# A change to a kernel

A Trainium2 kernel in raw Bass. Each change is traced through the code before it is run; then its result is given, and at the end why.

## The inputs

From the reference program:

~~~python
D_MODEL = 1024
BATCH = 1
SEQ = 256
DEPTH = 2
HEAD_DIM = 64
N_HEADS = D_MODEL // HEAD_DIM
D_MIX = N_HEADS * HEAD_DIM
H_A = N_HEADS // 2
H_B = N_HEADS - H_A
H_C = N_HEADS // 2
H_D = N_HEADS - H_C
D_FF = 256 * ((8 * D_MODEL + 3 * 256 - 1) // (3 * 256))
FFN_RES_WEIGHT = 0.5
Q_BLOCK = 128
MOBA_BLOCK = 256
MOBA_TOPK = 3
MOBA_Q_BLOCK = 64
DILATED_BRANCHES = ((128, 1), (512, 4), (2048, 16))
ROPE_THETA = 10000.0
RMS_EPS = 1e-6
N_EVEN = (DEPTH + 1) // 2
N_ODD = DEPTH // 2
DEPTH_2 = 1
NORM_EPS = 1e-6
PLE_DIM = 256
RW_HEADS = 8
RW_HEAD_DIM = 64
RW_WIDTH = RW_HEADS * RW_HEAD_DIM
RW_DECAY_LORA = 64
RW_ICLR_LORA = 64
RW_GATE_LORA = 128
RW_GN_EPS = 64e-5
RW_COLS = 3 * RW_WIDTH + 2 * RW_DECAY_LORA + 2 * RW_ICLR_LORA + RW_GATE_LORA
MLA_HEADS = 8
MLA_NOPE_DIM = 64
MLA_ROPE_DIM = 32
MLA_V_DIM = 64
MLA_QK_DIM = MLA_NOPE_DIM + MLA_ROPE_DIM
MLA_Q_RANK = 256
MLA_KV_RANK = 128
MLA_COLS = MLA_Q_RANK + MLA_KV_RANK + MLA_ROPE_DIM
N_BRANCHES = 2
def setup_inputs(seed=0):
    out = dict(first_inputs(seed))
    for name, value in second_inputs(seed + 1).items():
        if name != "x":
            out[name + "_2"] = value
    return out
def setup_inputs(seed=0):
    import zlib
    import numpy as np
    out = dict(_drawn_inputs(seed))
    spreads = {}
    factors = {'norm_ffn1': 2.891,
     'g_q_b': 7.936,
     'g_k_b': 8.0,
     'b_f': 3.716,
     'g_q_c': 6.557,
     'g_k_c': 6.888,
     'g_q_d': 8.0,
     'g_k_d': 8.0,
     'norm_ffn2': 3.442,
     'rw_w2_2': 64.0,
     'rw_a0_2': 3.967,
     'rw_k_k_2': 28.072,
     'rw_k_a_2': 8.646,
     'rw_gn_w_2': 26.584,
     'rw_gn_b_2': 64.0,
     'mla_g_qa_2': 8.0,
     'mla_g_kva_2': 5.497,
     'g_ple_2': 63.96,
     'rw_r_k_2': 5.367,
     'g_ffn_2': 8.0,
     'peer_u_2': 2.873}
    for name, (base, spread) in spreads.items():
        noise = np.random.default_rng([zlib.crc32(name.encode()), seed]).standard_normal(out[name].shape)
        drawn = base * np.exp(spread * noise) if base else spread * noise
        out[name] = __import__('jax').numpy.asarray(drawn.astype(out[name].dtype))
    for name, factor in factors.items():
        out[name] = (out[name] * factor).astype(out[name].dtype)
    return out
~~~

## The kernel

This version passes the check below. Parts that the changes do not touch are left out, as marked.

~~~python
from contextlib import ExitStack
import concourse.bass as bass
import numpy as np
from concourse import mybir
F32 = mybir.dt.float32
U32 = mybir.dt.uint32
F32R = mybir.dt.float32r
I32 = mybir.dt.int32
ACT = mybir.ActivationFunctionType
ALU = mybir.AluOpType
AX = mybir.AxisListType
P = 128
T = 256
# ... lines 14 to 99 left out
    for name, at in VEC.items():
# ... lines 101 to 108 left out
def build(nc, A, out):
    ctx = ExitStack()
    with ctx:
        sb = lambda name, shape, dt=F32: ctx.enter_context(nc.sbuf_tensor(name + "_sb", shape, dt))
        sem = lambda name: ctx.enter_context(nc.semaphore(name))
# ... lines 114 to 118 left out
        RING = 6
# ... lines 120 to 130 left out
        bank = [ctx.enter_context(nc.psum_tensor(f"bank{b}", [P, 512], F32)) for b in range(8)]
        def view(at, *shape, dt=None):
            n = int(np.prod(shape))
            assert at + n <= ARENA
            v = arena[:, at : at + n]
            if dt is not None:
                v = v.bitcast(dt)
            names = "abcde"[: len(shape)]
            if len(shape) == 1:
                return v
            return v.rearrange(f"p ({' '.join(names)}) -> p {' '.join(names)}", **{n_: s for n_, s in zip(names[1:], shape[1:])})
# ... lines 142 to 145 left out
        loaded_x, loaded_c, loaded_v = sem("loaded_x"), sem("loaded_c"), sem("loaded_v")
        slot_loaded = [sem(f"slot{i}_loaded") for i in range(RING)]
        slot_free = sem("slot_free")
        sq_ready, xn_ready = sem("sq_ready"), sem("xn_ready")
# ... lines 150 to 157 stand in the diff
            if name not in named:
                named[name] = sem(name)
            return named[name]
        SCALE = {0: 0.125, 1: 0.125, 2: 96.0 ** -0.5}
        fast = lambda name, shape, at_: nc.alloc_sbuf_tensor_at(name + "_sb", shape, F32R, offset=at_)
        hi_ready, split_ready, pair_used = sem("hi_ready"), sem("split_ready"), sem("pair_used")
        xh_ready, hraw_ready, hh_ready = sem("xh_ready"), sem("hraw_ready"), sem("hh_ready")
# ... lines 165 to 194 left out
        def place(kind, g):
            if (kind, g) in (("down", 0), ("up", 1)):
                return 3 if kind == "down" else 4
# ... lines 198 to 204 stand in the diff
            fill_of[label] = (b, fills[b])
        def fill_begin(pe, label):
            b, n = fill_of[label]
            if n > 1:
                pe.wait_ge(free[b], n - 1)
            return bank[b]
        def fill_end(ins, label):
            ins.then_inc(full[fill_of[label][0]], 1)
        def take(eng, label):
            b, n = fill_of[label]
            eng.wait_ge(full[b], n)
            return bank[b]
        def give(ins, label):
            ins.then_inc(free[fill_of[label][0]], 1)
        def filled(eng, label):
            b, n = fill_of[label]
            eng.wait_ge(full[b], n)
        def emptied(eng, label):
            b, n = fill_of[label]
            eng.wait_ge(free[b], n)
# ... lines 225 to 227 left out
            def link(self, eng, ins):
                ins.then_inc(self.s, 1)
                self.n += 1
                eng.wait_ge(self.s, self.n)
        at = {}
# ... lines 233 to 237 left out
            at["ffn", 2 * l + 1] = k; k += 3 * GROUPS
        at["rope"] = k; k += 1
# ... lines 240 to 247 stand in the diff
        at["pg"] = k; k += 4
        split_at = [(at[phase], {"ffn": FFN_SLOTS, "qkv": QKV_SLOTS, "in2": IN2_SLOTS - IN2_FIRST if phase[1] else IN2_FIRST}[phase[0]])
# ... lines 250 to 256 left out
        slot = lambda k, *shape: ring[:, k % RING, 0 : int(np.prod(shape))].rearrange("p (k n) -> p k n", k=shape[0])
        ffn_w = [
            (A["ffn1_w_gate"][0], A["ffn1_w_up"][0], A["ffn1_w_down"][0]),
            (A["ffn2_w_gate"][0], A["ffn2_w_up"][0], A["ffn2_w_down"][0]),
            (A["ffn1_w_gate"][1], A["ffn1_w_up"][1], A["ffn1_w_down"][1]),
            (A["ffn2_w_gate"][1], A["ffn2_w_up"][1], A["ffn2_w_down"][1]),
# ... lines 263 to 265 left out
        rows = lambda w: w.rearrange("(k p) n -> p k n", p=P)
# ... lines 267 to 275 left out
        MIXT = [view(12064 + 256 * j, 256) for j in range(2)]
# ... lines 277 to 294 left out
        PAIRS = {0: (4, 5, 6, 7), 1: (4, 5, 6, 7, 0, 1, 2, 3), 2: (0, 1, 2, 3)}
# ... lines 296 to 335 left out
        def plan_soft(l, n):
            for t in range(n + 4):
# ... lines 338 to 344 left out
                if t >= 4:
                    plan(("mt", l, t - 4), 7)
        US = view(0, 15, T)
        GATES = view(3840, 16, T)
        YM = view(7936, 4, T)
        YR = view(8960, 4, T)
# ... lines 351 to 354 left out
        KR = view(14624, T)
        CQN = view(14880, 2, T)
        CKVN = view(15392, T)
        QM = view(3840, 8, T)
# ... lines 359 to 363 left out
        MIXM = [view(18720 + 256 * j, 256) for j in range(2)]
# ... lines 365 to 397 left out
        LORA = [view(8960, 512), view(9472, 512), view(8448, 512)]
        MG = view(9984, 8, T)
# ... lines 400 to 405 stand in the diff
        ACC = [view(6144, D), view(2048, D)]
        SCR = view(7168, 2, P)
# ... lines 408 to 474 left out
        for pair in range(2):
            for d in range(2):
                plan(("lw", d, pair), 2 * d + pair)
        for pair in range(2):
            for d in range(2):
                plan(("la", d, pair), 4 * (1 - d) + pair)
        for pair in range(2):
            plan(("lg", pair), 2 + pair)
# ... lines 483 to 494 left out
        for w in range(4):
# ... lines 496 to 500 left out
            for l in range(7):
                for u in range(4):
                    plan(("W", w, l, u), u)
# ... lines 504 to 509 stand in the diff
                    for u in range(4 if w < 2 else 0):
                        plan(("bkt", 4 * WAVES[w][0] + u), 4 + u)
# ... lines 512 to 517 left out
                    plan(("ST", w, u), 4 + u)
        for j in range(2):
            plan(("gmean", j), j)
# ... lines 521 to 527 stand in the diff
        for m in range(4):
            plan(("y", 2, m), m)
        plan_norm(7)
# ... lines 531 to 554 left out
        def _(sp):
            def fetch(k, dst, src, i=0, wait=True):
                if wait and k >= RING:
                    who, n = freed(k - RING)
                    sp.wait_ge(who, n + RING * i)
                sp.dma_start(dst, src).then_inc(slot_loaded[k % RING], 16)
            def ffn(f):
                gate, up, down = ffn_w[f]
                def part(kind, g, i=0):
                    k = at["ffn", f] + place(kind, g)
                    n0 = i * 512 + g * 256
                    if kind == "down":
                        fetch(k, slot(k, 2, D), down[bass.ds(n0, 256), :].rearrange("(k p) n -> p k n", p=P), i)
                    else:
                        fetch(k, slot(k, KC, 256), rows(gate if kind == "gate" else up)[:, :, bass.ds(n0, 256)], i)
# ... lines 570 to 583 left out
            def square(k0, w, n):
                for s in range(n):
                    fetch(k0 + s, slot(k0 + s, KC, 256), rows(w)[:, :, s * 256 : (s + 1) * 256])
            sp.wait_ge(loaded_x, 16)
            for l, w_in in ((0, A["w_in_ab"][0]), (1, A["w_in_cd"][0])):
                ffn(2 * l)
                for s in range(QKV_SLOTS):
                    n0 = 2 * D + 256 * s if s < 4 else QK_STEPS[s - 4] * P
                    fetch(at["qkv", l] + s, slot(at["qkv", l] + s, KC, 256), rows(w_in)[:, :, n0 : n0 + 256])
                square(at["wo", l], A["w_out"][l], 4)
                ffn(2 * l + 1)
            w2 = A["w_in_2"][0]
            fetch(at["rope"], slot(at["rope"], KC, 32), rows(w2)[:, :, 2304:2336])
            def in2(i):
                k, n0 = in2_slot(i), 256 * IN2_ORDER[i]
                fetch(k, slot(k, KC, 256), rows(w2)[:, :, n0 : n0 + 256])
            for i in range(IN2_FIRST):
                in2(i)
            k = at["mla"]
            fetch(k, slot(k, 2, 768), rows(A["mla_w_qup_2"][0]))
# ... lines 604 to 616 stand in the diff
            fetch(k, slot(k, 2, 1024), rows(A["w_ple_proj_2"][0]))
            square(at["pg"], A["w_ple_gate_2"][0], 4)
            for tb in range(2):
                for m in range(4):
                    sp.wait_ge(S("tail_xn"), KC * tail_step(9, tb) + 2 * m + 2)
                    sp.dma_start(rows(out)[:, 2 * m : 2 * m + 2, tokens_of(tb)], xn[:, 2 * m : 2 * m + 2, tokens_of(tb)])\
# ... lines 623 to 625 left out
        def _(pe):
            owed = [0]
            owed_pairs = [0]
            def mm(dst, lhsT, rhs, start, stop_, loose=False):
                return pe.matmul(dst, lhsT, rhs, start=start, stop=stop_, skip_group_check=loose)
# ... lines 631 to 634 left out
            def release(ins):
                assert not (owed[0] and owed_pairs[0])
                for n, who in ((owed, slot_free), (owed_pairs, pair_used)):
                    if n[0]:
                        ins.then_inc(who, n[0])
                        n[0] = 0
            def have(k, i=0):
                pe.wait_ge(slot_loaded[k % RING], 16 * (k // RING + 1) + 16 * i)
            def norm(n):
                dst = fill_begin(pe, ("ssq", n))
                for k in range(KC):
# ... lines 646 to 648 left out
                    if k == 0:
                        release(ins)
                fill_end(ins, ("ssq", n))
            def ffn(f, n):
                base, base_s = CHUNKS * f, SPLIT0["ffn", f]
                def gate_up(c, i):
                    b, s, g = bank[4 + c % 2], c % 2, c // 2
                    if c >= 2:
                        pe.wait_ge(scaled, base + c - 1 + 4 * i)
                    for j, kind in enumerate(("gate", "up")):
# ... lines 659 to 663 left out
                        for kk in range(KC):
# ... lines 665 to 668 left out
                            if c == 0 and j + kk == 0:
                                release(first)
# ... lines 671 to 709 left out
            def out_product(l, n_wait, src, order=range(KC)):
# ... lines 711 to 732 left out
            def soft_scores(l, i):
                pair = PAIRS[l][i]
# ... lines 735 to 781 left out
            def soft_mixed(l, i):
                b = fill_begin(pe, ("mt", l, i))
                emptied(pe, ("ov", l, i))
                src = (MIXM if l == 2 else MIXT)[i % 2]
# ... lines 786 to 840 left out
            def layer(l):
# ... lines 842 to 883 left out
                if l == 1:
                    b = fill_begin(pe, ("forget", 1))
                    pe.wait_ge(S("wf_loaded"), 16)
                    for kk in range(KC):
                        ins = mm(b[0:8, 0:T], WF[:, kk, :], xh[:, kk, :].bitcast(F32), kk == 0, False)
                        if kk == 0:
                            release(ins)
# ... lines 891 to 895 left out
                if l == 0:
# ... lines 897 to 899 left out
                    out_product(l, lambda kk: emptied(pe, ("o", 0, kk) if kk < 4 else ("mt", 0, kk - 4)), MIX)
                else:
                    soft(1, 8)
                    out_product(l, lambda kk: emptied(pe, ("mt", 1, (kk + 4) % 8)), MIX, PAIRS[1])
            def second_in():
                def rope_key():
                    have(at["rope"])
                    w = slot(at["rope"], KC, 32)
                    b = fill_begin(pe, ("u", 18))
                    for kk in range(KC):
                        pe.wait_ge(xn_ready, KC * 6 + kk + 1)
                        ins = mm(b[64:96, 0:T], w[:, kk, :], xn[:, kk, :], kk == 0, kk == KC - 1)
                        if kk == 0:
                            release(ins)
                    fill_end(ins, ("u", 18))
                    owed[0] += 1
                def chunks(i):
                    pe.wait_ge(split_ready, SPLIT0["in2", 0] + i + 1)
                    w = [part.rearrange("p (k n) -> p k n", k=KC) for part in (in2_hi(i), in2_lo(i))]
                    for half in range(2):
# ... lines 920 to 922 left out
                        for kk in range(KC):
# ... lines 924 to 927 left out
                            if kk == 0:
                                release(first)
# ... lines 930 to 941 left out
                lora()
                chunks(8)
# ... lines 944 to 950 stand in the diff
                for kk in range(KC):
                    ins = mm(b[:, 0:T], slot(k, KC, 256)[:, kk, (m % 2) * P : (m % 2 + 1) * P], xn[:, kk, :], kk == 0, kk == KC - 1)
                    if kk == 0:
                        release(ins)
                fill_end(ins, ("gate", m))
                owed[0] += m % 2
            def gates(first, last):
                for m in range(first, last):
                    gate(m)
            def latent_squares():
                pe.wait_ge(S("csq_ready"), 2)
                b = fill_begin(pe, ("mssq", 0))
                release(mm(b[:, 0:T], C("ones", P), TMPM[:, 0, :], True, False))
# ... lines 964 to 966 left out
            def queries_keys():
                kq = at["mla"]
                wq, wkv = slot(kq, 2, 768), slot(kq + 1, 1, 1024)
                have(kq)
                pe.wait_ge(S("cn_ready"), 3)
                for h in range(8):
                    b = fill_begin(pe, ("mq", h))
                    for kk in range(2):
                        ins = mm(b[0:96, 0:T], wq[:, kk, h * 96 : h * 96 + 96], CQN[:, kk, :], kk == 0, kk == 1)
                        if h + kk == 0:
                            release(ins)
                    fill_end(ins, ("mq", h))
                owed[0] += 1
                have(kq + 1)
# ... lines 981 to 983 left out
            def turns():
                for j in range(5):
                    b = fill_begin(pe, ("mrot", j))
                    if j < 4:
                        emptied(pe, ("mq", 2 * j))
                        emptied(pe, ("mq", 2 * j + 1))
                        src = QM[64:96, 2 * j : 2 * j + 2, :].rearrange("p a b -> p (a b)")
                    else:
                        emptied(pe, ("u", 18))
                        src = KR[64:96, :]
                    for n0 in range(0, 512 if j < 4 else T, T):
                        ins = mm(b[64:96, n0 : n0 + T], C("turn_mla", 32)[64:96, :], src[:, n0 : n0 + T], True, True)
                        if j + n0 == 0:
                            release(ins)
                    fill_end(ins, ("mrot", j))
            def lora():
# ... lines 1000 to 1002 left out
                for j, name in enumerate(("lw", "la")):
                    for pair in range(2):
                        b = [fill_begin(pe, (name, d, pair)) for d in range(2)]
                        for half in range(2):
                            cols = slice((2 * pair + half) * P, (2 * pair + half + 1) * P)
                            for d in range(2):
                                ps = slice(64 * d, 64 * d + 64)
                                ins = mm(b[d][:, half * T : (half + 1) * T], LORA[j][ps, cols], US[ps, 12 + j, :], True, True)
                                if j + pair + half + d == 0:
                                    release(ins)
                                if half:
                                    fill_end(ins, (name, d, pair))
                for pair in range(2):
                    b = fill_begin(pe, ("lg", pair))
                    for half in range(2):
                        hp = 2 * pair + half
                        ins = mm(b[:, half * T : (half + 1) * T], LORA[2][:, hp * P : (hp + 1) * P], US[:, 14, :], True, True)
                    fill_end(ins, ("lg", pair))
            def key_squares():
                for j in range(2):
                    b = fill_begin(pe, ("kkss", j))
                    pe.wait_ge(S("kksq_ready"), 1)
                    for i in range(2):
                        ins = mm(b[:, i * T : (i + 1) * T], C("heads", P), KQ[:, 2 * j + i, :], True, True)
                        if j + i == 0:
                            release(ins)
                    fill_end(ins, ("kkss", j))
            def values():
                wkv = slot(at["mla"] + 1, 1, 1024)
# ... lines 1032 to 1035 left out
                owed[0] += 1
            def latent():
                pe.wait_ge(S("mrope_ready"), 2)
# ... lines 1039 to 1044 stand in the diff
                    pe.wait_ge(S("shifted"), 3)
                    b = fill_begin(pe, ("vtm", j))
                    for i in range(2):
                        ins = pe.transpose(b[:, i * P : (i + 1) * P], US[:, 8 + 2 * half + i, c * P : (c + 1) * P], ident)
                        if j + i == 0:
                            release(ins)
                    fill_end(ins, ("vtm", j))
                gates(0, 6)
                pe.wait_ge(S("bonus_in_ready"), 1)
                for j in range(2):
# ... lines 1055 to 1063 stand in the diff
                            ps = slice(64 * e, 64 * e + 64)
                            b = fill_begin(pe, ("gram", w, u, e))
                            ar = AR[ps, j, c, :, :].rearrange("p a b -> p (a b)")
# ... lines 1067 to 1070 left out
                    for l in range(7):
# ... lines 1072 to 1110 left out
                        for u in range(4):
                            b = fill_begin(pe, ("TT", w, l, u))
                            emptied(pe, ("W", w, l, u))
                            for e in range(2):
# ... lines 1115 to 1117 left out
                                for ps in HALF:
                                    mm(b[ps, HALF[e]], TNTT[u][ps, 1, e, :], WW[u][ps, e, :], True, True)
# ... lines 1120 to 1125 stand in the diff
                        emptied(pe, ("TT", w, 6, u))
                        for e in range(2):
# ... lines 1128 to 1152 left out
                for name in ("gmean", "gvar"):
                    if name == "gvar":
                        gate(15)
                    for j in range(2):
# ... lines 1157 to 1161 left out
                            pe.wait_ge(S("ysq_ready"), 1)
                        src = YR if name == "gmean" else sq
# ... lines 1164 to 1186 stand in the diff
                    b = fill_begin(pe, ("sc", h))
                    emptied(pe, ("pq", 2 * h))
# ... lines 1189 to 1194 left out
                def query(m):
                    h, c = m // 2, m % 2
                    k = at["wq"] + h
                    if c == 0:
                        have(k)
                    b = fill_begin(pe, ("pq", m))
                    for kk in range(KC):
                        if m == 0:
                            pe.wait_ge(xn_ready, KC * 7 + kk + 1)
                        ins = mm(b[:, 0:T], slot(k, KC, 256)[:, kk, c * P : (c + 1) * P], xn[:, kk, :], kk == 0, kk == KC - 1)
                        if kk == 0:
                            release(ins)
                    fill_end(ins, ("pq", m))
                    if c == 1:
                        owed[0] += 1
                        scores(h)
                def tokens():
                    for j in range(4):
                        b = fill_begin(pe, ("htok", j))
                        for i in range(4):
                            ins = pe.transpose(b[:, i * P : (i + 1) * P], xn[:, 4 * (j % 2) + i, (j // 2) * P : (j // 2 + 1) * P], ident)
                            if j + i == 0:
                                release(ins)
                        fill_end(ins, ("htok", j))
                def projection(first):
                    k = at["pp"]
                    if first == 0:
                        have(k)
                        pe.wait_ge(S("p_loaded"), 16)
                    for m in range(first, first + 4):
                        b = fill_begin(pe, ("pp", m))
                        for kk in range(2):
                            ins = mm(b[:, 0:T], slot(k, 2, 1024)[:, kk, m * P : (m + 1) * P], PIN[:, kk, :], kk == 0, kk == 1)
                            if m + kk == first:
                                release(ins)
                        fill_end(ins, ("pp", m))
                    owed[0] += first == 4
# ... lines 1232 to 1310 left out
        def _(act):
            chain = Chain(act_done)
            act.dma_start(xT[:, :, :], rows(A["xT"])).then_inc(loaded_x, 16)
            act.dma_start(con[:, 0:NFIRST], A["con"][:, 0:NFIRST]).then_inc(loaded_c, 16)
            act.dma_start(vec[:, :], A["vec"]).then_inc(loaded_v, 16)
# ... lines 1316 to 1318 left out
            def high(f, kind, g, i=0):
# ... lines 1320 to 1324 left out
                act.activation(whi(f, kind, g), ring[:, k % RING, :], ACT.Copy).then_inc(hi_ready, 1)
            def high_qkv(l, s):
# ... lines 1327 to 1330 left out
                act.activation(qhi(s), ring[:, k % RING, :], ACT.Copy).then_inc(hi_ready, 1)
            def high_in2(s):
# ... lines 1333 to 1336 left out
                act.activation(in2_hi(s), ring[:, k % RING, :], ACT.Copy).then_inc(hi_ready, 1)
            def norm(n):
# ... lines 1339 to 1344 left out
                if n <= 5:
                    name, c0 = norm_g[n]
                    for m in range(4):
                        residual_done(act, n, [m])
                        for k in (2 * m, 2 * m + 1):
                            act.activation(xh[:, k, :], xT[:, k, :], ACT.Copy, scale=V(name, c0 + k)).then_inc(xh_ready, 1)
# ... lines 1351 to 1358 left out
            def root(n):
                if n == 6:
                    high_in2(0)
                src = take(act, ("ssq", n))
# ... lines 1363 to 1365 left out
            def ffn(f, n):
# ... lines 1367 to 1373 left out
                def chunk(c, i=0):
# ... lines 1375 to 1378 left out
                    act.activation(HH[:, c % 2, :], h, ACT.Copy).then_inc(hh_ready, 1)
                    for kind, g in splits_after(c):
                        high(f, kind, g, i)
                    if c == 2 and f == 0:
                        act.dma_start(con[:, NFIRST:NCON], A["con"][:, NFIRST:NCON]).then_inc(S("masks_loaded"), 16)
                        act.dma_start(WF, rows(A["w_in_cd"][0])[:, :, 3 * D : 3 * D + 8]).then_inc(S("wf_loaded"), 16)
                        act.dma_start(small[0:8, 40:41], A["b_f"].rearrange("a n -> n a")).then_inc(S("bf_loaded"), 16)
# ... lines 1386 to 1398 left out
            def soft_exp(l, i):
                for e in range(2):
                    j = (2 * i + e) % 6
                    if l == 2:
                        act.wait_ge(S("max_ready"), 2 * i + e + 1)
                        src, dst = take(act, ("s", l, i, e)), PR2[j]
# ... lines 1405 to 1428 left out
            def stick_keep(p):
                zl = [ZL[2 * (p % 2) + e] for e in range(2)]
                for e in range(2):
                    act.wait_ge(S("z_ready"), 2 * p + e + 1)
                    act.activation(zl[e], bank[fill_of["z", 0, p, e][0]][:, 0:384], ACT.Abs).then_inc(S("abs_ready"), 1)
# ... lines 1434 to 1489 left out
            def second_in():
                for k in range(KC):
                    act.wait_ge(xn_ready, KC * 6 + k + 1)
                    act.activation(x2h[:, k, :], xn[:, k, :], ACT.Copy).then_inc(S("x2h_ready"), 1)
                high_in2(1)
                act.dma_start(LORA[0], A["rw_w2_2"][0].rearrange("d l n -> (d l) n")).then_inc(S("lora_loaded"), 16)
                act.dma_start(LORA[1], A["rw_a2_2"][0].rearrange("d l n -> (d l) n")).then_inc(S("lora_loaded"), 16)
                act.dma_start(LORA[2], A["rw_g2_2"][0]).then_inc(S("lora_loaded"), 16)
# ... lines 1498 to 1530 left out
                for h in range(8):
                    b = take(act, ("mq", h))
                    give(act.activation(QM[0:96, h, :], b[0:96, 0:T], ACT.Copy), ("mq", h))
                for h in range(8):
                    b = take(act, ("mk", h))
                    give(act.activation(KM[0:64, h, :], b[0:64, 0:T], ACT.Copy), ("mk", h))
# ... lines 1537 to 1546 left out
                for name, to in (("lw", None), ("la", RATE)):
                    for pair in range(2):
                        for d in range(2):
                            b = take(act, (name, d, pair))
                            for half in range(2):
                                j, cols = 4 * d + 2 * pair + half, b[:, half * T : (half + 1) * T]
# ... lines 1553 to 1557 left out
                            give(ins, (name, d, pair))
                for pair in range(2):
                    b = take(act, ("lg", pair))
                    give(act.activation(G2[pair][:, :, :], b[:, 0:512].rearrange("p (a t) -> p a t", a=2), ACT.Copy), ("lg", pair))
                chunks(8)
                act.preload_act_table_set("natural_log_exp_and_others")
                for j in range(2):
                    b = take(act, ("mv", j))
                    give(act.activation(VM[:, j, :, 0:HD], b[:, 0:512].rearrange("p (a c) -> p a c", a=8), ACT.Copy), ("mv", j))
            def gates(ms):
                for m in ms:
                    b = take(act, ("gate", m))
                    give(act.activation(GATES[:, m, :], b[:, 0:T], ACT.Copy), ("gate", m))
            def latent():
# ... lines 1572 to 1577 left out
                def factors(d):
                    if d == 0:
                        act.wait_ge(S("rest_ready"), 1)
                        for e in range(2):
                            for pair in range(2):
                                emptied(act, ("la", e, pair))
                    for j in range(4 * d, 4 * d + 4):
# ... lines 1585 to 1590 stand in the diff
                act.wait_ge(S("decay_ready"), 1)
                for d, (q, q_in, s) in enumerate(((CF, CE, -DECAY), (CE, CF, DECAY))):
# ... lines 1593 to 1598 left out
                for hp in range(4):
                    act.activation(sq[:, hp, :], US[:, hp, :], ACT.Copy, scale=V("rw_r_k_2", hp)).then_inc(S("rk_ready"), 1)
                act.wait_ge(S("rate_ready"), 2)
                for j in range(4):
                    b = take(act, ("vtm", j))
                    give(act.activation(VTM[:, j // 2, (j % 2) * T : (j % 2 + 1) * T], b[:, 0:T], ACT.Copy), ("vtm", j))
                gates(range(0, 6))
                for w, (d, c) in enumerate(WAVES):
                    for u in range(4):
                        emptied(act, ("gram", w, u, 0))
                        emptied(act, ("gram", w, u, 1))
                        for ps in HALF:
                            act.activation(NC[u][ps, :, :], M4[u][ps, :, 0, ps], ACT.Copy).then_inc(S("blocks_ready"), 1)
                    gates(WAVE_GATES[w])
                    for u in range(4):
                        b = take(act, ("X", w, u))
                        give(act.activation(XX[u], b[:, 0:P], ACT.Copy), ("X", w, u))
                    if w == 0:
                        act.wait_ge(S("bonus_in_ready"), 1)
                    for j in range(4 * d, 4 * d + 4 if w < 2 else 0):
                        b = take(act, ("bkt", j))
                        give(act.activation(BKTM[:, j, :, :], b[:, 0:T].rearrange("p (k n) -> p k n", k=2), ACT.Copy), ("bkt", j))
                    for l in range(1, 7):
                        ps = HALF[1 - d] if l == 6 else slice(0, P)
# ... lines 1623 to 1628 stand in the diff
                act.preload_act_table_set("natural_log_exp_and_others")
                for j in range(2):
                    emptied(act, ("gmean", j))
                act.activation(sq[:, 0:4, :], YR, ACT.Square).then_inc(S("ysq_ready"), 1)
# ... lines 1633 to 1640 left out
                gates([15])
                act.preload_act_table(ACT.Sigmoid)
# ... lines 1643 to 1651 stand in the diff
                def query_out(m):
                    b = take(act, ("pq", m))
                    give(act.activation(QP[:, m % 4, :], b[:, 0:T], ACT.Copy), ("pq", m))
# ... lines 1655 to 1659 left out
                    act.activation(SC[0][:, 2 * h : 2 * h + 2, :], sc[:, 0, :, :], ACT.Copy)
                    give(act.activation(SC[1][:, 2 * h : 2 * h + 2, :], sc[:, 1, :, :], ACT.Copy), ("sc", h))
                def sums_out(tb):
                    act.wait_ge(S("v_used"), 128 * (tb + 1))
                    for half in range(2):
                        act.activation(ACC[tb][:, 512 * half : 512 * half + 512], bank[2 * tb + half][:, :],
                                       ACT.Copy).then_inc(S("sums_out"), 1)
# ... lines 1667 to 1684 left out
                for m in range(2 * FIRST_HEADS):
                    query_out(m)
                    if m == 1:
                        for j in range(4):
                            b = take(act, ("htok", j))
                            give(act.activation(HTOK[:, j // 2, (j % 2) * 512 : (j % 2 + 1) * 512], b[:, 0:512], ACT.Copy), ("htok", j))
                for u, (tb, h) in enumerate(UNITS):
# ... lines 1692 to 1700 left out
                    for e in range(0, 16, 2 if u == 15 else 1):
# ... lines 1702 to 1719 left out
                        act.activation(DG[q % ND], ident, ACT.Copy, scale=WT[:, tb, 16 * h + e : 16 * h + e + 1]).then_inc(S("diag_ready"), 1)
# ... lines 1721 to 1747 left out
        def _(dve):
# ... lines 1749 to 1856 left out
                give(dve.tensor_copy(dst[:, PAIRS[l][i], :], b[:, 0:T]), ("mt", l, i))
# ... lines 1858 to 2062 left out
            def recurrence():
# ... lines 2064 to 2090 left out
                for w, (d, c) in enumerate(WAVES):
# ... lines 2092 to 2121 left out
                    for u in range(4):
                        b = take(dve, ("O", w, u))
                        y = YR[:, u, c * P : (c + 1) * P]
# ... lines 2125 to 2137 left out
                for j in range(2):
                    b = take(dve, ("gmean", j))
                    ys = flat(YR[:, 2 * j : 2 * j + 2, :])
# ... lines 2141 to 2145 left out
                link(dve.tensor_tensor(YR, YR, sq[:, 4:8, :], ALU.mult))
                for hp in range(4):
                    ins = dve.tensor_scalar(YR[:, hp, :], YR[:, hp, :], V("rw_gn_w_2", hp), V("rw_gn_b_2", hp), ALU.mult, ALU.add)
                link(ins)
                link(dve.tensor_tensor(YR, YR, US[:, 0:4, :], ALU.add))
                for pair in range(2):
                    emptied(dve, ("lg", pair))
                dve.tensor_tensor(YR[:, 0:2, :], YR[:, 0:2, :], G2[0][:, :, :], ALU.mult).then_inc(S("y_rw_ready"), 1)
# ... lines 2154 to 2167 stand in the diff
                for r in range(2):
                    src = scratch if r else scores
                    lo = slice(8 * r, 8 * r + 8)
                    for j in range(n):
                        ins = dve.max(vals[j][:, lo], src[j])
                    link(ins)
                    for j in range(n):
                        ins = dve.max_index(idx[j][:, lo], vals[j][:, lo], src[j])
                        if r == 0:
                            ins = dve.match_replace(scratch[j], vals[j][:, lo], src[j], -3.0e38)
# ... lines 2178 to 2182 left out
            def best_sums(tb, heads):
# ... lines 2184 to 2192 left out
                for half, (op, m) in enumerate(((ALU.logical_shift_right, 4), (ALU.bitwise_and, 15))):
# ... lines 2194 to 2212 left out
            def experts():
# ... lines 2214 to 2232 left out
                def normed(n, tb):
                    name, c0 = norm_g[n]
                    dve.wait_ge(S("tail_rstd"), tail_step(n, tb) + 1)
                    for k in range(KC):
                        dve.scalar_tensor_tensor(out=xn[:, k, tokens_of(tb)], in0=xT[:, k, tokens_of(tb)], scalar=V(name, c0 + k),
                                                 in1=rstd[:, tokens_of(tb)], op0=ALU.mult, op1=ALU.mult).then_inc(S("tail_xn"), 1)
# ... lines 2239 to 2250 left out
                for u, (tb, h) in enumerate(UNITS):
                    for e in range(16):
# ... lines 2253 to 2262 left out
                        if u == 12 and e == 2:
                            normed(8, 0)
                        if u == 15 and e == 2:
                            side(0)
                        if u + 2 < 16:
                            if e == 5:
                                emptied(dve, ("sc", UNITS[u + 2][1]))
                                best_keys(UNITS[u + 2][0], [UNITS[u + 2][1]])
                            if e == 9:
# ... lines 2272 to 2277 stand in the diff
                    if e == 1:
                        dve.wait_ge(S("u_used"), 256)
# ... lines 2280 to 2288 left out
                dve.wait_ge(S("v_summed"), 8)
                dve.wait_ge(S("v_used"), 248)
# ... lines 2291 to 2297 stand in the diff
                normed(9, 1)
            for l in range(2):
# ... lines 2300 to 2310 left out
        def _(pool):
# ... lines 2312 to 2337 left out
            pool.dma_start(POS[64:96, :], A["positions"].partition_broadcast(32)).then_inc(S("pos_loaded"), 16)
# ... lines 2339 to 2342 left out
            for w, (d, c) in enumerate(WAVES):
# ... lines 2344 to 2388 left out
    take = lambda name: np.ascontiguousarray(np.asarray(inputs[name]))
# ... lines 2390 to 2410 left out
~~~

## The check

Each version is built for the chip and then run in the instruction-level simulator with its race detector on. The run must end, and the outputs must be finite and agree with the reference within bounds. A version can fail by a data race, a semaphore race, a deadlock, NaN or inf, wrong values, a read of memory that it has not written, or a refusal by the build. The simulator fills memory that was never written with NaN and refuses most reads of bytes that still belong to an earlier tile.

## Change 1, to the kernel above

~~~diff
--- before.py
+++ after.py
@@ -150,8 +150,9 @@
         x_ready, y_ready = sem("x_ready"), sem("y_ready")
         gu_ready, silu_ready, h_ready = sem("gu_ready"), sem("silu_ready"), sem("h_ready")
         scaled = sem("scaled")
-        full = [sem(f"bank{b}_full") for b in range(8)]
-        free = [sem(f"bank{b}_free") for b in range(8)]
+        bank.append(bank[7][:, 256:512])
+        full = [sem(f"bank{b}_full") for b in range(9)]
+        free = [sem(f"bank{b}_free") for b in range(9)]
         dve_done, act_done, pool_done = sem("dve_done"), sem("act_done"), sem("pool_done")
         named = {}
         def S(name):
@@ -198,7 +199,7 @@
             if kind == "down":
                 return 3 * g + 4 if g < GROUPS - 1 else FFN_SLOTS - 1
             return (max(3 * g - 1, 0)) + (kind == "up")
-        fill_of, fills = {}, [0] * 8
+        fill_of, fills = {}, [0] * 9
         def plan(label, b):
             fills[b] += 1
             assert label not in fill_of, label
@@ -240,8 +241,13 @@
         at["in2", 0] = k; k += IN2_FIRST
         at["mla"] = k; k += 2
         at["in2", 1] = k; k += IN2_SLOTS - IN2_FIRST
-        at["gates"] = k; k += 8
-        at["br"] = k; k += 4
+        for s in range(5):
+            at["gates", s] = k; k += 1
+        at["br", 0] = k; k += 1
+        for s in range(5, 8):
+            at["gates", s] = k; k += 1
+        for s in range(1, 4):
+            at["br", s] = k; k += 1
         at["wo", 2] = k; k += 4
         at["wq"] = k; k += 8
         at["pp"] = k; k += 1
@@ -400,6 +406,8 @@
         MT = view(12032, 8, T)
         WAVES = [(0, 0), (1, 1), (0, 1), (1, 0)]
         WAVE_GATES = [(6, 7, 8), (9, 10), (11, 12), (13, 14)]
+        WAVE_BRANCH = [(0, 1), (2, 3), (4,), (5,)]
+        MTW = view(2048, 6, T)
         HTOK = view(0, 2, D)
         SC = [view(2048, 16, P), view(4096, 16, P)]
         QP = view(6144, 4, T)
@@ -504,6 +512,8 @@
                 if l:
                     for u in range(4):
                         plan(("TT", w, l, u), 4 + u)
+                    for m in WAVE_BRANCH[w][l - 5 : l - 4] if l >= 5 else ():
+                        plan(("br", 1, m), 8)
                 else:
                     for u in range(4):
                         plan(("X", w, u), u)
@@ -521,7 +531,7 @@
         plan(("gate", 15), 4)
         for j in range(2):
             plan(("gvar", j), 2 + j)
-        for m in range(8):
+        for m in (6, 7):
             plan(("br", 1, m), 4 + m % 4)
         for m in range(8):
             plan(("br", 0, m), m % 4)
@@ -604,13 +614,19 @@
             fetch(k + 1, slot(k + 1, 1, 1024), rows(A["mla_w_kvup_2"][0]))
             for i in range(IN2_FIRST, IN2_SLOTS):
                 in2(i)
-            for s in range(8):
-                k = at["gates"] + s
+            def gate_weights(s):
+                k = at["gates", s]
                 fetch(k, slot(k, KC, 256), rows(w2)[:, :, 2336 + 256 * s : 2592 + 256 * s])
-            k = at["br"]
-            for j, w in enumerate((A["w_br_mla_2"][0], A["w_br_rwkv_2"][0])):
-                for s in range(2):
-                    fetch(k + 2 * j + s, slot(k + 2 * j + s, 4, 512), rows(w)[:, :, s * 512 : (s + 1) * 512])
+            def branch_weights(s):
+                k, w = at["br", s], (A["w_br_mla_2"][0], A["w_br_rwkv_2"][0])[s // 2]
+                fetch(k, slot(k, 4, 512), rows(w)[:, :, s % 2 * 512 : (s % 2 + 1) * 512])
+            for s in range(5):
+                gate_weights(s)
+            branch_weights(0)
+            for s in range(5, 8):
+                gate_weights(s)
+            for s in range(1, 4):
+                branch_weights(s)
             square(at["wo", 2], A["w_out_2"][0], 4)
             square(at["wq"], A["peer_w_q_2"][0], 8)
             k = at["pp"]
@@ -944,7 +960,7 @@
                 key_squares()
                 values()
             def gate(m):
-                k = at["gates"] + m // 2
+                k = at["gates", m // 2]
                 if m % 2 == 0:
                     have(k)
                 b = fill_begin(pe, ("gate", m))
@@ -1039,6 +1055,19 @@
                 for h in (4, 5, 6, 7):
                     emptied(pe, ("mk", h))
                 soft(2, 4)
+            def branch_part(branch, m):
+                src = YM if branch else YR
+                k = at["br", 2 * (1 - branch) + m // 4]
+                b = fill_begin(pe, ("br", branch, m))
+                if m % 4 == 0:
+                    have(k)
+                for kk in range(4):
+                    ins = mm(b[:, 0:T], slot(k, 4, 512)[:, kk, (m % 4) * P : (m % 4 + 1) * P], src[:, kk, :], kk == 0, kk == 3)
+                    if kk == 0:
+                        release(ins)
+                fill_end(ins, ("br", branch, m))
+                if m % 4 == 3:
+                    owed[0] += 1
             def recurrence():
                 for j in range(4):
                     c, half = j // 2, j % 2
@@ -1055,9 +1084,13 @@
                     b = fill_begin(pe, ("bonus", j))
                     fill_end(mm(b[:, 0:512], C("heads", P), US[:, 4 + 2 * j : 6 + 2 * j, :].rearrange("p a b -> p (a b)"), True, True),
                              ("bonus", j))
+                for pair in range(4):
+                    emptied(pe, ("mt", 2, pair))
                 for w, (d, c) in enumerate(WAVES):
                     if w < 2:
                         pe.wait_ge(S("ops_ready"), d + 1)
+                    if w:
+                        emptied(pe, ("br", 1, WAVE_BRANCH[w - 1][-1]))
                     for u in range(4):
                         j = 4 * d + u
                         for e in range(2):
@@ -1120,6 +1153,8 @@
                                 for ps in HALF:
                                     ins = mm(b[ps, P + e * HD : P + (e + 1) * HD], WW[u][ps, e, :], TNTT[u][ps, 1, e, :], True, True)
                             fill_end(ins, ("TT", w, l, u))
+                        for m in WAVE_BRANCH[w][l - 5 : l - 4] if l >= 5 else ():
+                            branch_part(1, m)
                     for u in range(4):
                         b = fill_begin(pe, ("U", w, u))
                         emptied(pe, ("X", w, u))
@@ -1164,23 +1199,11 @@
                         fill_end(mm(b[:, 0:512], C("heads", P), src[:, 2 * j : 2 * j + 2, :].rearrange("p a b -> p (a b)"), True, True),
                                  (name, j))
             def branches_out():
-                for pair in range(4):
-                    emptied(pe, ("mt", 2, pair))
-                for branch, src in ((1, YM), (0, YR)):
-                    if branch == 0:
-                        pe.wait_ge(S("y_rw_ready"), 2)
-                    for m in range(8):
-                        k = at["br"] + 2 * (1 - branch) + m // 4
-                        b = fill_begin(pe, ("br", branch, m))
-                        if m % 4 == 0:
-                            have(k)
-                        for kk in range(4):
-                            ins = mm(b[:, 0:T], slot(k, 4, 512)[:, kk, (m % 4) * P : (m % 4 + 1) * P], src[:, kk, :], kk == 0, kk == 3)
-                            if kk == 0:
-                                release(ins)
-                        fill_end(ins, ("br", branch, m))
-                        if m % 4 == 3:
-                            owed[0] += 1
+                for m in (6, 7):
+                    branch_part(1, m)
+                pe.wait_ge(S("y_rw_ready"), 2)
+                for m in range(8):
+                    branch_part(0, m)
                 out_product(2, lambda kk: pe.wait_ge(S("merged"), kk + 1), MG)
             def experts():
                 def scores(h):
@@ -1585,6 +1608,9 @@
                         act.activation(KD[:, j, :], RATE[:, j, :], ACT.Identity, bias=REST[:, j % 4 : j % 4 + 1],
                                        scale=V("rw_k_a_2", j % 4)).then_inc(S("factor_ready"), 1)
                 soft(2, 4, {1: key_roots, 4: lambda: factors(0), 5: lambda: factors(1)})
+            def branch_out(m):
+                b = take(act, ("br", 1, m))
+                give(act.activation(MTW[:, m, :] if m < 6 else MT[:, m, :], b[:, 0:T], ACT.Copy), ("br", 1, m))
             def recurrence():
                 for u in range(4):
                     emptied(act, ("mt", 2, u))
@@ -1623,6 +1649,8 @@
                         for u in range(4):
                             b = take(act, ("W", w, l, u))
                             give(act.activation(WW[u][ps, :, :].rearrange("p a b -> p (a b)"), b[ps, 0:P], ACT.Copy), ("W", w, l, u))
+                        for m in WAVE_BRANCH[w][l - 5 : l - 4] if l >= 5 else ():
+                            branch_out(m)
                     for u in range(4):
                         b = take(act, ("U", w, u))
                         give(act.activation(UU[u], b[:, 0:P], ACT.Copy), ("U", w, u))
@@ -1643,9 +1671,8 @@
                 for m in (14, 15):
                     emptied(act, ("gate", m))
                 act.activation(GATES, GATES, ACT.Sigmoid).then_inc(S("gates_ready"), 1)
-                for m in range(8):
-                    b = take(act, ("br", 1, m))
-                    give(act.activation(MT[:, m, :], b[:, 0:T], ACT.Copy), ("br", 1, m))
+                for m in (6, 7):
+                    branch_out(m)
                 act.dma_start(PIN, rows(A["pT"])).then_inc(S("p_loaded"), 16)
                 act.dma_start(KEYS, A["sub_keys_t"].rearrange("h d k -> d h k")).then_inc(S("keys_loaded"), 16)
             def experts():
@@ -2154,14 +2181,16 @@
                 dve.tensor_tensor(YR[:, 2:4, :], YR[:, 2:4, :], G2[1][:, :, :], ALU.mult).then_inc(S("y_rw_ready"), 1)
             def branches_out():
                 dve.wait_ge(S("gates_ready"), 1)
-                for m in range(4, 8):
+                emptied(dve, ("br", 1, 5))
+                link(dve.tensor_tensor(MTW, MTW, GATES[:, 8:14, :], ALU.mult))
+                for m in (6, 7):
                     emptied(dve, ("br", 1, m))
-                link(dve.tensor_tensor(MT, MT, GATES[:, 8:16, :], ALU.mult))
+                link(dve.tensor_tensor(MT[:, 6:8, :], MT[:, 6:8, :], GATES[:, 14:16, :], ALU.mult))
                 for m in range(8):
                     b = take(dve, ("br", 0, m))
                     give(dve.tensor_tensor(MG[:, m, :], GATES[:, m, :], b[:, 0:T], ALU.mult), ("br", 0, m))
                     emptied(dve, ("br", 0, m))
-                    dve.tensor_tensor(MG[:, m, :], MG[:, m, :], MT[:, m, :], ALU.add).then_inc(S("merged"), 1)
+                    dve.tensor_tensor(MG[:, m, :], MG[:, m, :], (MTW if m < 6 else MT)[:, m, :], ALU.add).then_inc(S("merged"), 1)
                 residual(("y", 2))
             def top16(scores, scratch, vals, idx):
                 n = len(scores)
@@ -2272,6 +2301,7 @@
                                 best_sums(UNITS[u + 2][0], [UNITS[u + 2][1]])
                                 rows_of(u + 2)
                 weights(15)
+                normed(9, 0)
                 for e in range(1, 16, 2):
                     n = 240 + e
                     w = WT[:, 1, 16 * 7 + e : 16 * 7 + e + 1]
@@ -2291,7 +2321,6 @@
                 for half in range(2):
                     cols = slice(512 * half, 512 * half + 512)
                     dve.tensor_tensor(ACC[1][:, cols], VSUM[:, cols], bank[2 + half][:, :], ALU.add).then_inc(S("sums_out"), 1)
-                normed(9, 0)
                 back(1)
                 normed(8, 1)
                 side(1)
~~~

### Trace

1. The hunks, in order.
 - `bank.append(bank[7][:, 256:512])` adds entry 8, the upper 1 KiB of physical PSUM bank 7. `full` and `free` grow to 9 semaphores.
 - `fills` grows to 9 counters.
 - `at["gates", s]` and `at["br", s]` reorder ring slots: gates 0-4, br 0, gates 5-7, br 1-3.
 - `WAVE_BRANCH` and `MTW = view(2048, 6, T)` (arena 2048..3583) are new.
 - `plan(("br", 1, m), 8)` for m 0..5; m 6, 7 stay on banks 6, 7.
 - SP fetches follow the new slot order.
 - `gate` uses the new key; `branch_part` is new on PE; `recurrence` gains `mt` waits, a per-wave wait on the last branch and calls after l = 5, 6; `branches_out` shrinks.
 - ACT gains `branch_out` into MTW or MT.
 - DVE multiplies MTW and MT[6:8] by GATES, and adds from MTW or MT.
 - DVE moves `normed(9, 0)` ahead of the odd-e loop.

2. Ring order. Could a fetch wait for a slot freed later than it is needed? Taking gates 0 as position 0, the finishing order on PE is: gates 3 (m=7, wave 0), gates 4 (m=9, wave 1), br 0 (m=3, wave 1, l=6), gates 5 (m=11, wave 2), gates 6 (m=13, wave 3), gates 7 (m=15, in gvar), br 1 (m=7). That equals the layout order, so a cumulative `slot_free` count stays meaningful. br 1 is position 9 and refills position 3, freed with wave 0; it is needed at m=4 in wave 2. The key `at["br", 2 * (1 - branch) + m // 4]` gives br 0 and 1 for branch 1, and 2 and 3 for branch 0, matching `branch_weights`. The ring holds.

3. Counts on entry 8. Fills run m = 0 (wave 0, l=5), 1 (l=6), 2, 3, 4, 5, with n = 1..6. `WAVE_BRANCH[w][l - 5 : l - 4]` yields one m at l=5, and at l=6 only for waves 0 and 1. PE waits `free[8]` >= n-1, and ACT waits `full[8]` >= n and gives one. Does ACT block PE? For wave 0, l=5, ACT first copies W for four u, which PE needs for TT; then it waits for br 0, which PE issues after the TT loop. No cycle appears, and ACT's program order matches PE's.

4. MTW bytes. US is view(0, 15, T), so MTW covers US rows 8..13. PE's transposes of US[8:12] and lora reads of US[12:14] precede the waves. The bonus stage probably reads the values too, but DVE lines 2064-2090 and the Pool lines are left out, so that reader cannot be dated. SC and ACC[1] also start at 2048, yet `scores` follows norm 7, which follows `("y", 2)` and `merged`. On the printed lines there is no conflict.

5. YM. The branch-1 product now reads YM during the waves. The waits `emptied(pe, ("mt", 2, pair))` moved with it, ahead of the wave loop, so all four rows are written. `y_rw_ready` still guards YR for branch 0.

6. DVE merge. `emptied(dve, ("br", 1, 5))` asks `free[8]` >= 6, so all six ACT writes of MTW are complete. `gates_ready` covers GATES. MT[6:8] waits banks 6 and 7. `link` orders each product before the add. Operands are F32 SBUF of equal shape, 6 x 256 and 2 x 256, which is legal.

7. `normed(9, 0)`. It waits `tail_rstd` for step (9, 0), after `side(0)` at u=15, e=2. The sequence (8,0), (9,0), (8,1), (9,1) is unchanged, so `tail_xn` keeps its numbering. Whether ACT reaches that root before needing DVE's odd-e results lies in lines left out; no cycle can be shown.

8. Accumulation in the shared bank. The start of branch m clears the bits of the whole of bank 7. Is a group open there? The printed TT matmuls run start True, stop True within columns 0..255 (last slice P + e*HD to 256), and the four branch matmuls are consecutive on PE. Their own columns accumulate correctly. Values survive on this account.

9. Bank 7 as a physical bank. TT u=3 is planned on 4+3 = 7. At wave 0, l=5, PE does `fill_end(ins, ("TT", w, l, u))` for u=3, which lets its consumer start reading bank 7 columns 0..255. The next PE instructions are `branch_part(1, 0)`: `fill_begin` has n=1, so there is no wait; `have` waits only on an early DMA. The matmuls then write bank 7 columns 256..511, all 128 partitions. What orders them after the TT read? Only `free[7]` could, and `branch_part` waits on `free[8]`. Nothing closes it.

10. The opposite direction. After br 0 is full, ACT's `branch_out` reads columns 256..511. PE goes on to W at l=6 (banks 0-3) and TT l=6 u=3 in bank 7, whose `fill_begin` waits `free[7]`, not `free[8]`. The next wait on the branch is `emptied(pe, ("br", 1, WAVE_BRANCH[w - 1][-1]))` at the following wave. At l=6 of waves 0 and 1 the following branch fill waits `free[8]`, but that too is after TT u=3. ACT's read of br 0 and the TT reader's access of bank 7 are likewise unordered against each other.

11. Does disjointness of columns help? The Trainium skill's PSUM page says two engines on one bank and quadrant at the same time collide even at disjoint columns, with an error and wrong reads, and that guarding must be by bank and quadrant, not address. Both accesses here span all four quadrants. Splitting the semaphores of one physical bank into `free[7]` and `free[8]` removes exactly that guard.

12. Weighing. Ring order, counts, keys, shapes and the merge close. The US rows under MTW and the moved `normed(9, 0)` depend on lines not printed. The fault visible in print is the unordered sharing of physical bank 7 between PE's branch write and the TT reader, first met in wave 0 at l=5 and recurring each wave. The remaining doubt is whether the race detector compares banks or only bytes. The forecast is a data race in the form of a PSUM bank conflict.

Verdict before the run: it fails with a data race (chance of passing: 32 in 100).

### Result

The version failed with a data race.

~~~text
PsumBankConflict: PSUM bank conflict (core 0): DVE READ(bank7) and the earlier PE WRITE(bank7) both use PSUM bank 7, partitions 64-95, and nothing orders them: the earlier instruction is PE instruction #8964 and engine DVE is only synchronized with PE instructions through #8960.
Prior Instruction I-6995 :  PE Matmult out=[dt.float32@bank7_set+256:[[512, 128], [1, 256]]] in=[dt.float32@arena_sb_set+8704:[[28416, 128], [1, 256]], dt.float32@ring_sb_set+3584:[[12288, 128], [1, 128]]] start_tensor_calc=False stop_tensor_calc=True tile_size=(128, 128) tile_position=(0, 0)  update:S[bank8_full]++1
Current Instruction I-14313 : DVE TensorTensor wait:S[bank7_free]>=47 out=[dt.float32@arena_sb_set+1844736:[[28416, 64], [1, 128]]] in=[dt.float32@arena_sb_set+1844608:[[28416, 64], [1, 128]], dt.float32@bank7_set+32896:[[512, 64], [1, 128]]] op=AluOpType.add 
~~~

## Why change 1 failed

Another version passed the same check. Against the failing version:

~~~diff
--- before.py
+++ after.py
@@ -150,9 +150,8 @@
         x_ready, y_ready = sem("x_ready"), sem("y_ready")
         gu_ready, silu_ready, h_ready = sem("gu_ready"), sem("silu_ready"), sem("h_ready")
         scaled = sem("scaled")
-        bank.append(bank[7][:, 256:512])
-        full = [sem(f"bank{b}_full") for b in range(9)]
-        free = [sem(f"bank{b}_free") for b in range(9)]
+        full = [sem(f"bank{b}_full") for b in range(8)]
+        free = [sem(f"bank{b}_free") for b in range(8)]
         dve_done, act_done, pool_done = sem("dve_done"), sem("act_done"), sem("pool_done")
         named = {}
         def S(name):
@@ -199,7 +198,7 @@
             if kind == "down":
                 return 3 * g + 4 if g < GROUPS - 1 else FFN_SLOTS - 1
             return (max(3 * g - 1, 0)) + (kind == "up")
-        fill_of, fills = {}, [0] * 9
+        fill_of, fills = {}, [0] * 8
         def plan(label, b):
             fills[b] += 1
             assert label not in fill_of, label
@@ -513,7 +512,7 @@
                     for u in range(4):
                         plan(("TT", w, l, u), 4 + u)
                     for m in WAVE_BRANCH[w][l - 5 : l - 4] if l >= 5 else ():
-                        plan(("br", 1, m), 8)
+                        plan(("br", 1, m), 3)
                 else:
                     for u in range(4):
                         plan(("X", w, u), u)
@@ -1089,8 +1088,6 @@
                 for w, (d, c) in enumerate(WAVES):
                     if w < 2:
                         pe.wait_ge(S("ops_ready"), d + 1)
-                    if w:
-                        emptied(pe, ("br", 1, WAVE_BRANCH[w - 1][-1]))
                     for u in range(4):
                         j = 4 * d + u
                         for e in range(2):
~~~

`bank.append(bank[7][:, 256:512])` gives half of physical bank 7 a second pair of semaphores. `TT` for u=3 is planned on 4 + 3 = 7. `branch_part` follows directly, and its `fill_begin` consults only `free[8]`.

In the message the PE write starts at column 256. Its moving operand is at 8704 = 7936 + 3·256, so it is `YM` at kk=3, and its update is `bank8_full`. The DVE read at 32896 = 64·512 + 128 covers columns 128 to 255 from partition 64. The bytes are disjoint, but the bank and quadrant are the same. DVE is synchronized through #8960 and the write is #8964. That fits four branch matmuls right after the last `TT` matmul (likely; the DVE lines are not printed).

The deciding rule is in the Trainium skill's PSUM page and in the message: two engines must be ordered per bank and quadrant, not per address.

The repair drops the alias (hunks 1 and 2) and plans these fills on bank 3, whose own `free[3]` orders them after W u=3 (hunk 3). That count also replaces the wave wait (hunk 4). This is a cure.

A chip would be harmed: TensorE writing while VectorE reads raises `PSUM_COLLISION` and mostly spoils the read, at disjoint columns too. This was not run on a chip. The earlier kernel planned all eight on banks 4 to 7 under their own `free`.

The trace in hindsight. The forecast was right. Step 9 decided it, with step 11 supplying the bank rule.

Step 10's "The next wait on the branch is `emptied(pe, ...)`" does not hold for the l=5 branch of waves 0 and 1, as its own following sentence shows: in wave 0 the next wait is `fill_begin` for m=1 at l=6, needing `free[8]` >= 1. What step 10 misses is that PE's l=6 `TT` is already behind ACT's read of m=0, because `emptied(pe, ("W", w, l, u))` needs a W copy that ACT issues after `branch_out` on its FIFO queue. The l=5 `TT` reader against that ACT read does remain unordered; the passing version puts them in banks 7 and 3.

Step 11 is too wide in "Both accesses here span all four quadrants": the DVE read in the message covers partitions 64 to 127, which is two quadrants. One shared quadrant is enough for the conflict.

The result settles step 12's doubt: between two engines in PSUM, the detector compares bank and quadrant, not only bytes. Steps 4 and 7 rested on left-out lines; the passing version keeps both edits. The reader in step 9 was unseen; the message names DVE.

To carry over. When a change splits a PSUM bank into column views with separate semaphores, check that every pair of engines using the physical bank is still ordered per bank and quadrant, since disjoint columns do not protect them.
